# A change to a kernel

A Trainium2 kernel in raw Bass. Each change is traced through the code before it is run; then its result is given, and at the end why.

## The inputs

From the reference program:

~~~python
D_MODEL = 1024
BATCH = 1
SEQ = 128
DEPTH = 2
DEC_BATCH = 1
DEC_SEQ = 512
PAST_LEN = 128
GRID_W = 64
POS_BASE = 10000.0
N_EVEN = (DEPTH + 1) // 2
N_ODD = DEPTH // 2
N_DIR = 2
A_HEADS = 12
A_HEAD_DIM = 64
D_A = A_HEADS * A_HEAD_DIM
DECAY_LORA = 64
AAA_LORA = 64
GATE_LORA = 128
B_GROUPS = 4
B_GROUP_DIM = 64
D_B = B_GROUPS * B_GROUP_DIM
D_C = 512
CONV_WIDTH = 31
D_HEADS = 4
D_HEAD_DIM = 128
D_D = D_HEADS * D_HEAD_DIM
CHUNK = 128
N_EXPERTS = 16
D_EXPERT = 1024
EC_FACTOR = 2
RMS_EPS = 1e-6
LN_EPS = 1e-5
GN_EPS = 64e-5
kernel_name = 'hybrid_rwkv7_fnet_conformer_gmlp_ec_moe_diffusion_step'
~~~

The reference program's inputs, by name, type and shape:

~~~text
x_prompt: float32 [1, 128, 1024]
x_sample: float32 [1, 512, 1024]
state_wkv: float32 [1, 1, 2, 12, 64, 64]
c: float32 [1, 1024]
c_ctx: float32 [1024]
mod_w: float32 [2, 1024, 6144]
mod_b: float32 [2, 6144]
norm_mix: float32 [2, 1024]
norm_ffn: float32 [2, 1024]
final_norm: float32 [1024]
ev_w_in: float32 [1, 1024, 2560]
ev_w_out: float32 [1, 1024, 1024]
ev_mu_rkv: float32 [1, 3, 768]
ev_mu_wag: float32 [1, 3, 1024]
ev_w0: float32 [1, 2, 768]
ev_w1: float32 [1, 2, 1024, 64]
ev_w2: float32 [1, 2, 64, 768]
ev_a0: float32 [1, 2, 768]
ev_a1: float32 [1, 2, 1024, 64]
ev_a2: float32 [1, 2, 64, 768]
ev_g1: float32 [1, 1024, 128]
ev_g2: float32 [1, 128, 768]
ev_k_k: float32 [1, 768]
ev_k_a: float32 [1, 768]
ev_r_k: float32 [1, 12, 64]
ev_gn_w: float32 [1, 768]
ev_gn_b: float32 [1, 768]
od_w_in: float32 [1, 1024, 2048]
od_w_out: float32 [1, 1024, 1024]
od_conv_w: float32 [1, 31, 512]
od_conv_b: float32 [1, 512]
od_cln_g: float32 [1, 512]
od_cln_b: float32 [1, 512]
od_vln_g: float32 [1, 512]
od_vln_b: float32 [1, 512]
od_w_s: float32 [1, 4, 128, 128]
od_b_s: float32 [1, 4, 128]
moe_router: float32 [2, 1024, 16]
moe_router_b: float32 [2, 16]
moe_w_gate: float32 [2, 16, 1024, 1024]
moe_w_up: float32 [2, 16, 1024, 1024]
moe_w_down: float32 [2, 16, 1024, 1024]
~~~

## The kernel

This version passes the check below. Parts that the changes do not touch are left out, as marked.

~~~python
from contextlib import ExitStack, contextmanager
import numpy as np
import concourse.bass as bass
from concourse import mybir
ALU = mybir.AluOpType
ACT = mybir.ActivationFunctionType
AX = mybir.AxisListType
F32 = mybir.dt.float32
F32R = mybir.dt.float32r
U8 = mybir.dt.uint8
U32 = mybir.dt.uint32
P = 128
D = 1024
KC = D // P
NS, NP = 512, 128
T = NS + NP
NT = T // P
ST = NS // P
SEGS = ((0, 0, NS), (1, NS, T))
HP = 6
HD = 64
E = 16
CAPS, CAPP = 2 * NS // E, 2 * NP // E
# ... lines 24 to 26 left out
EXPH = float(np.exp(-0.5))
# ... lines 28 to 30 left out
for _name, _w in (("mod_b", 96), ("norm_mix", 16), ("norm_ffn", 16), ("final", 8), ("mu_wag", 24), ("cond", 16),
                  ("conv_w", 4 * TAPS), ("conv_b", 4), ("cln_g", 4), ("cln_b", 4), ("vln_g", 4), ("vln_b", 4)):
    VEC[_name] = (_n, _n + _w)
    _n += _w
# ... lines 35 to 41 stand in the diff
NKEEP = CST["rsel"][1]
HPV = dict(mu=0, w0=3, a0=5, k_k=7, k_a=8, r_k=9, gn_w=10, gn_b=11)
NHPV = 12
def bcast(ap, axis, n):
    ap = ap.unsqueeze(axis)
    shape = list(ap.shape)
    shape[axis] = n
    return ap.broadcast_to(shape)
def build(nc, t):
    ctx = ExitStack()
    with ctx:
        def sb(name, shape, dt=F32):
            return ctx.enter_context(nc.sbuf_tensor(name, shape, dt))
        lasting, passing = {}, {}
        scope = []
        def sem(name):
            if name.startswith(("slab", "act_done", "dve_done", "pool_done", "sp_done", "pe_done", "swdma")):
                if name not in lasting:
                    lasting[name] = ctx.enter_context(nc.semaphore(name))
                return lasting[name]
            if name not in passing:
                passing[name] = scope[-1].enter_context(nc.semaphore(name))
            return passing[name]
# ... lines 65 to 72 left out
        x = sb("x", [P, KC, T])
        h = sb("h", [P, KC, T])
        vec = sb("vec", [P, NVEC])
        cst = sb("cst", [P, NKEEP])
        mod = sb("mod", [P, 2, 6, KC, 2])
        gain = sb("gain", [P, 4, KC, 2])
        mean1024 = sb("mean1024", [P, P])
        mean512 = sb("mean512", [P, P])
# ... lines 81 to 86 stand in the diff
        def pair(q):
            return psf[:, q * 1024:q * 1024 + T]
        def token_sums(q):
            return ps[:, 2 * q + 1, 384:384 + NT]
        def square_x(act, m):
            act.wait_ge(sem("x_ready"), 1).then_inc(sem("x_ready"), -1)
            if m == 4:
                act.wait_ge(sem("xsq_used"), 1).then_inc(sem("xsq_used"), -1)
            act.activation(h[:, m % 4], x[:, m], ACT.Square).then_inc(sem("xsq_ready"), 1)
        def sum_x(pe, k, q=3):
            pe.wait_ge(sem("xsq_ready"), 4).then_inc(sem("xsq_ready"), -4)
            for a, b in ((0, NS), (NS, T)):
                for i in range(4):
                    last = pe.matmul(pair(q)[32 * i:32 * i + 32, a:b], mean1024[:, 0:32], h[:, i, a:b], start=k == 0, stop=k == 1, tile_position=(0, 32 * i))
            if k == 0:
# ... lines 102 to 107 stand in the diff
        def turn_sums(pe, q=3):
            pe.wait_ge(sem("xsums_copied"), 1).then_inc(sem("xsums_copied"), -1)
            for tt in range(NT):
                last = pe.matmul(token_sums(q)[:, tt:tt + 1], h[:, 4, tt * P:(tt + 1) * P], C("rsel")[:, 0:1], start=True, stop=True)
            return last
        def keep_busy(pe, bank, n):
            for _ in range(n):
                pe.matmul(ps[:, bank, 0:P], ident, ident, start=True, stop=True)
# ... lines 116 to 118 left out
        def C(name):
            lo, hi = CST[name]
            return cst[:, lo:hi] if hi <= NKEEP else work["tables"][:, lo - NKEEP:hi - NKEEP]
# ... lines 122 to 135 left out
        ident = C("ident")
        for name in [f"slab{n}" for n in range(8)] + ["slab_free"] + ["act_done", "dve_done", "pool_done", "sp_done", "pe_done"]:
            sem(name)
        act_done, dve_done, pool_done, sp_done = (sem(e + "_done") for e in ("act", "dve", "pool", "sp"))
        @contextmanager
        def mixer_memory(layer):
            with ExitStack() as mem:
                mix = mem.enter_context(nc.sbuf_tensor(f"mix_{layer}", [P, KC, T], F32))
                lora = mem.enter_context(nc.sbuf_tensor(f"lora_{layer}", [P, 3, T], F32))
                tables = mem.enter_context(nc.sbuf_tensor(f"tables_{layer}", [P, NCST - NKEEP], F32))
                m8 = mem.enter_context(nc.sbuf_tensor(f"m8_{layer}", [P, LEVELS, 2, 2 * HD], U8))
                size = 32416
                area = mem.enter_context(nc.sbuf_tensor(f"wk_{layer}", [P, size], F32))
                work.update(area=area, size=size, mix=mix, lora=lora, tables=tables, m8=m8)
                yield
                work.clear()
        RAW = 6
        @contextmanager
        def expert_memory(layer):
            with ExitStack() as mem:
                def tile(name, shape, dt=F32):
                    work[name] = mem.enter_context(nc.sbuf_tensor(f"{name}_{layer}", shape, dt))
                tile("raw", [P, RAW, 4, D])
# ... lines 159 to 164 stand in the diff
                work.update(area=work["raw"][:, RAW - 1:].rearrange("p a c n -> p (a c n)"), size=4 * D)
                yield
                work.clear()
        def root_rates(act, q=3):
            act.activation(tokstat[:, 0], token_sums(q), ACT.Sqrt, bias=eps[:, 0:1]).then_inc(sem("ms_root"), 1)
        def token_rates(dve):
            dve.wait_ge(sem("ms_root"), 1).then_inc(sem("ms_root"), -1)
            dve.reciprocal(tokstat[:, 1], tokstat[:, 0]).then_inc(sem("rate_ready"), 1)
        def spread_rates(pe):
            pe.wait_ge(sem("rate_ready"), 1).then_inc(sem("rate_ready"), -1)
            for tt in range(NT):
                last = pe.matmul(pair(0)[:, tt * P:(tt + 1) * P], bcast(tokstat[:, 1, tt], 1, P), ident, start=True, stop=True)
            last.then_inc(sem("spread"), 1)
        def scale_x(dve, l, n):
            dve.wait_ge(sem("spread"), 1).then_inc(sem("spread"), -1)
            def prompt(c):
                dve.wait_ge(sem("scaled_d"), 1).then_inc(sem("scaled_d"), -1)
                dve.tensor_scalar(h[:, c, NS:T], h[:, c, NS:T], gain[:, 2 * l + n, c, 1:2], mod[:, l, 3 * n, c, 1:2], ALU.mult, ALU.add).then_inc(sem("h_prompt"), 1)
            for c in range(KC):
                dve.tensor_tensor(h[:, c, 0:NS], x[:, c, 0:NS], pair(0)[:, 0:NS], ALU.mult).then_inc(sem("scaled"), 1)
                dve.tensor_tensor(h[:, c, NS:T], x[:, c, NS:T], pair(0)[:, NS:T], ALU.mult).then_inc(sem("scaled_d"), 1)
                if c:
                    prompt(c - 1)
            prompt(KC - 1)
        def shift_x(act, l, n):
            for c in range(KC):
                act.wait_ge(sem("scaled"), 1).then_inc(sem("scaled"), -1)
                act.activation(h[:, c, 0:NS], h[:, c, 0:NS], ACT.Identity, scale=gain[:, 2 * l + n, c, 0:1], bias=mod[:, l, 3 * n, c, 0:1]).then_inc(sem("h_sample"), 1)
        def norm(l, n, prefetch=None):
            with stage() as block:
                @block.scalar
                def _(act):
                    root_rates(act)
                    if n is not None:
                        shift_x(act, l, n)
                        act.wait_ge(sem("h_sample"), KC).then_inc(sem("h_sample"), -KC)
                @block.tensor
                def _(pe):
# ... lines 203 to 205 left out
                def _(dve):
                    token_rates(dve)
                    if n is not None:
                        scale_x(dve, l, n)
                        dve.wait_ge(sem("h_prompt"), KC).then_inc(sem("h_prompt"), -KC)
# ... lines 211 to 215 left out
                def _(sp):
# ... lines 217 to 228 left out
        def first_weights():
            cv = Carve(PAIR0[0])
# ... lines 231 to 243 left out
        def load_mods(sp, n):
            sp.wait_ge(sem("slab_free"), 1).then_inc(sem("slab_free"), -1)
            l, part, k = n // 12, n // 2 % 6, n % 2
            sp.dma_start(mod_ring()[:, n % RING], t["mod_w"][l, k * 512:(k + 1) * 512, part * D:(part + 1) * D].rearrange("(c p) n -> p c n", p=P)).then_inc(sem(f"slab{n % RING}"), 16)
        def mod_slab(pe, n):
# ... lines 249 to 258 left out
            if final:
                pe.drain().then_inc(sem("rows_ready"), 1)
        def mod_turn(pe, parts, bank=6):
# ... lines 262 to 266 left out
        def copy_rows(act):
            act.wait_ge(sem("rows_ready"), 1).then_inc(sem("rows_ready"), -1)
            act.activation(mod_rows(), psf[:, 6 * 512:8 * 512], ACT.Copy).then_inc(sem("rows_copied"), 1)
        def take_mods(dve, a, b, bank=6):
            dve.wait_ge(sem("mod_done"), 1).then_inc(sem("mod_done"), -1)
            out = mod[:, :, :, :, :].rearrange("p l s j r -> p (l s) j r")[:, a:b]
            bias = V("mod_b").rearrange("p (s j) -> p s j", j=KC)[:, a:b]
            got = ps[:, bank, 0:2 * KC * (b - a)].rearrange("p (j s r) -> p s j r", j=KC, r=2)
# ... lines 275 to 279 left out
        def take_gain(dve, l, n):
            part, g = ((1, "norm_mix"), (4, "norm_ffn"))[n]
# ... lines 282 to 284 left out
        def opening():
            mix, lora = work["mix"], work["lora"]
            cv = Carve()
# ... lines 288 to 291 left out
            cv = Carve(PAIR0[1])
# ... lines 293 to 301 left out
            dft64 = C("dft64")
            halves = ((0, NS), (NS, T))
            SUMS = 2
            with stage() as block:
                @block.sync
                def _(sp):
# ... lines 308 to 310 left out
                    sp.dma_start(work["tables"][:, :], t["cst"][:, NKEEP:]).then_inc(sem("const_in"), 16)
# ... lines 312 to 331 left out
                def _(pool):
# ... lines 333 to 354 left out
                def _(pe):
                    def channels(c):
                        pe.wait_ge(sem("h_sample"), 1).then_inc(sem("h_sample"), -1)
                        pe.wait_ge(sem("h_prompt"), 1).then_inc(sem("h_prompt"), -1)
# ... lines 359 to 419 left out
                def _(act):
                    def done(*names):
                        act.wait_ge(act_done, 1).then_inc(act_done, -1)
                        for name in names:
                            act.sem_inc(sem(name), 1)
# ... lines 425 to 453 left out
                def _(dve):
                    def done(n=1):
                        dve.wait_ge(dve_done, n).then_inc(dve_done, -n)
# ... lines 457 to 460 left out
                        dve.sem_inc(sem("h_prompt"), 1)
# ... lines 462 to 512 left out
        def even_heads():
            mix, lora, wk = work["mix"], work["lora"], work["area"]
# ... lines 515 to 522 left out
            wg = ca(P)
# ... lines 524 to 549 left out
            headones = C("headones")
            eye64 = C("eye64")
            tri = C("tri").rearrange("p (z n) -> p z n", z=2)
# ... lines 553 to 568 left out
            with stage() as block:
                @block.sync
                def _(sp):
# ... lines 572 to 617 left out
                def _(pe):
# ... lines 619 to 878 left out
                def _(act):
                    def done(*names):
                        act.wait_ge(act_done, 1).then_inc(act_done, -1)
                        for name in names:
                            act.sem_inc(sem(name), 1)
# ... lines 884 to 1028 left out
                def _(pool):
# ... lines 1030 to 1033 left out
                    with pool.Fori(0, HP) as i:
                        for s in (K, Q, VV):
                            src, out = raw[:, place[s]], shf[:, place[s]]
# ... lines 1037 to 1052 left out
                def _(dve):
                    def done(n=1):
                        dve.wait_ge(dve_done, n).then_inc(dve_done, -n)
# ... lines 1056 to 1079 left out
                    def shift(s):
                        src, out = raw[:, place[s]], shf[:, place[s]]
# ... lines 1082 to 1184 left out
                    def old_states():
                        dve.wait_ge(sem("state_in"), 16).then_inc(sem("state_in"), -16)
                        for hh in range(2):
                            lo, hi = hh * HD, hh * HD + HD
                            dve.tensor_scalar(s0[lo:hi, 0, 0, lo:hi], stin[lo:hi, 0], ec[lo:hi, 0, 0:1], None, ALU.mult).then_inc(dve_done, 1)
                            dve.tensor_scalar(s0[lo:hi, 1, ST - 1, lo:hi], stin[lo:hi, 1], ec[lo:hi, 1, ST - 1:ST], None, ALU.mult).then_inc(dve_done, 1)
                        dve.tensor_tensor(ecc[:, 0, 1:ST], ec[:, 0, 0:ST - 1], ec[:, 0, 1:ST], ALU.mult).then_inc(dve_done, 1)
                        dve.tensor_tensor(ecc[:, 1, 0:ST - 1], ec[:, 1, 0:ST - 1], ec[:, 1, 1:ST], ALU.mult).then_inc(dve_done, 1)
# ... lines 1193 to 1195 left out
                    def heads(i, following):
                        n = 0
                        for tt in range(NT):
                            for z in range(2):
                                for hh in range(2):
                                    dve.wait_ge(sem("mat_ready"), 1).then_inc(sem("mat_ready"), -1)
                                    dve.tensor_tensor(mat[:, tt, z, hh].rearrange("p k n -> p (k n)"), ps[:, 4 + (n + 2) % 4], tri[:, z], ALU.mult).then_inc(sem("mat_read"), 1)
# ... lines 1203 to 1221 left out
                        def advance(j):
# ... lines 1223 to 1225 left out
                            dve.tensor_tensor(stmp[:, 0:2], ps[:, 4, 0:2 * P].rearrange("p (u n) -> p u n", u=2), cells_of(s0f, j), ALU.add).then_inc(dve_done, 1)
                            done()
                            for z, nx in ((0, j + 1), (1, ST - 2 - j)):
                                dve.scalar_tensor_tensor(s0[:, z, nx], stmp[:, z], ecc[:, z, nx:nx + 1], headones, ALU.mult, ALU.mult).then_inc(dve_done, 1)
                            done(2)
                            dve.sem_inc(sem("s0_ready"), 1)
                            if j == 0:
                                for hh in range(2):
                                    lo, hi = hh * HD, hh * HD + HD
                                    for z in range(2):
                                        dve.tensor_scalar(sout[lo:hi, z], ps[lo:hi, 4, (2 + z) * P + lo:(2 + z) * P + hi], ec[lo:hi, z, ST:ST + 1], None, ALU.mult).then_inc(dve_done, 1)
# ... lines 1237 to 1280 left out
                    shift(Q)
# ... lines 1282 to 1284 left out
                    shift(VV)
# ... lines 1286 to 1291 left out
                        heads(i, True)
                    heads(HP - 1, False)
        def out_proj(l):
# ... lines 1295 to 1300 stand in the diff
                    for m in range(KC):
                        if m < 2:
                            last = out_chunk(pe, m, HP - 1, False, True)
                        else:
                            if m % 2 == 0:
# ... lines 1306 to 1320 stand in the diff
                        square_x(act, m)
# ... lines 1322 to 1329 stand in the diff
                        dve.wait_ge(dve_done, 2).then_inc(dve_done, -2)
                        dve.sem_inc(sem("out_read"), 1)
# ... lines 1332 to 1359 stand in the diff
                def _(pool):
                    pool.memset(zero, 0.0).then_inc(pool_done, 1)
                    pool.memset(idx[:, E:], 0).then_inc(pool_done, 1)
                    pool.memset(val[:, E:], 0.0).then_inc(pool_done, 1)
                    pool.memset(left, -1.0).then_inc(pool_done, 1)
                    pool.memset(vi, 0.0).then_inc(pool_done, 1)
# ... lines 1366 to 1407 stand in the diff
                        last = pe.matmul(ps[CAPS:CAP, 4, k * E:(k + 1) * E], vi[32:32 + E, k, 0:CAPP], ident[32:32 + E, 32:32 + E], start=True, stop=True, tile_position=(32, 64))
# ... lines 1409 to 1437 stand in the diff
                    dve.tensor_tensor(lg, lg, bcast(mx, 2, E), ALU.subtract).then_inc(sem("lg_ready"), 1)
                    dve.wait_ge(sem("exp_done"), 1).then_inc(sem("exp_done"), -1)
                    dve.tensor_reduce(mx, aff, AX.X, ALU.add).then_inc(dve_done, 1)
                    done()
                    dve.reciprocal(mx, mx).then_inc(dve_done, 1)
                    done()
                    dve.tensor_tensor(aff, aff, bcast(mx, 2, E), ALU.mult).then_inc(sem("aff_ready"), 1)
                    dve.wait_ge(sem("left_ready"), 1).then_inc(sem("left_ready"), -1)
                    dve.wait_ge(sem("affT_ready"), 1).then_inc(sem("affT_ready"), -1)
                    dve.tensor_copy(left[0:E], ps[0:E, 5]).then_inc(dve_done, 1)
                    dve.tensor_copy(left[32:32 + E, 0:NP], ps[32:32 + E, 6, 0:P]).then_inc(dve_done, 1)
                    done(2)
                    for n in range(CAPS // 8):
                        top = 48 if n < CAPP // 8 else E
# ... lines 1452 to 1459 left out
                    dve.tensor_copy(vi[0:E, 0], pick[0:E]).then_inc(dve_done, 1)
                    dve.tensor_scalar(vi[32:32 + E, 0, 0:CAPP], pick[32:32 + E, 0:CAPP], float(NS), None, ALU.add).then_inc(dve_done, 1)
# ... lines 1462 to 1464 left out
                    dve.tensor_copy(idx[:, 0:E], ps[0:CAP, 4, 0:E]).then_inc(dve_done, 1)
                    dve.tensor_scalar(val[:, 0:E], ps[0:CAP, 4, E:2 * E], 0.5, None, ALU.mult).then_inc(dve_done, 1)
                    done(2)
        def load_raw(sp, l, i, n):
            name, ee = (("moe_w_gate", 0), ("moe_w_up", 0), ("moe_w_gate", 1), ("moe_w_up", 1), ("moe_w_down", 0), ("moe_w_down", 1))[n // 2]
            w = t[name][l].rearrange("(q e) (k c p) n -> q e k p c n", e=2, k=2, p=P)
            src = w[i, ee, n % 2] if isinstance(i, int) else w[bass.ds(i, 1), ee, n % 2].rearrange("a p c n -> p (a c) n")
            sp.dma_start(work["raw"][:, n % RAW], src).then_inc(sem(f"slab{n % RAW}"), 16)
        def experts(l):
# ... lines 1474 to 1496 left out
            with stage() as block:
                @block.sync
                def _(sp):
# ... lines 1500 to 1517 left out
                def _(pool):
                    fetched = [l * (E // 2 + 1) * 16] * 2
                    added = l * E * 16
                    def fetch(ee, e):
                        pool.indirect_dma_start(xtok[:, ee], None, t["hrow"][:, :], bass.IndirectOffsetOnAxis(idx[:, e:e + 1], 0)).then_inc(sem(f"swdma_x{ee}"), 16)
# ... lines 1523 to 1552 left out
                def _(pe):
# ... lines 1554 to 1630 left out
                def _(act):
# ... lines 1632 to 1635 left out
                    def take_y(ee):
# ... lines 1637 to 1640 left out
                        for q in range(4):
                            act.activation(ys[CAPS:CAP, ee, 256 * q:256 * q + 256], ps[32 * q:32 * q + CAPP, bank_of(DOWN, ee) + 1, 0:256], ACT.Copy).then_inc(act_done, 1)
# ... lines 1643 to 1645 left out
                    def tanh_gate(ee):
                        act.wait_ge(sem("acc_ready"), 2).then_inc(sem("acc_ready"), -2)
                        act.activation(th, spread(bank_of(GATE, ee)), ACT.Tanh, scale=0.5).then_inc(sem("tanh_ready"), 1)
                    def copy_hid(ee):
                        act.wait_ge(sem("samples_turned"), 1).then_inc(sem("samples_turned"), -1)
                        act.activation(hid_slots(XS[ee])[0], turned_hid(4 * ee)[0], ACT.Copy).then_inc(sem("hT_ready"), 1)
# ... lines 1652 to 1672 left out
                def _(dve):
                    def two_experts(which):
                        dve.tensor_copy(half, vals[:, which]).then_inc(dve_done, 1)
                        dve.wait_ge(dve_done, 1).then_inc(dve_done, -1)
                        for ee in range(2):
                            dve.wait_ge(sem("tanh_ready"), 1).then_inc(sem("tanh_ready"), -1)
                            dve.scalar_tensor_tensor(th, th, 1.0, spread(bank_of(GATE, ee)), ALU.add, ALU.mult).then_inc(dve_done, 1)
# ... lines 1680 to 1699 left out
                    for m in range(KC):
                        dve.wait_ge(sem("sum_ready"), 1).then_inc(sem("sum_ready"), -1)
                        for r, a, b in SEGS:
                            dve.scalar_tensor_tensor(x[:, m, a:b], pair(m % 3)[:, a:b], mod[:, l, 5, m, r:r + 1], x[:, m, a:b], ALU.mult, ALU.add).then_inc(dve_done, 1)
# ... lines 1704 to 1711 left out
        def odd_mixer():
            PADW = 15
            W = T + 4 * PADW
            WO = W - 2 * PADW
# ... lines 1716 to 1719 left out
            cv = Carve()
            vn = cv(4, T)
            cv = Carve(4 * T + 4 * KC * 512)
# ... lines 1723 to 1731 left out
            cw = cv(4, TAPS)
            half = cv(2, 4)
# ... lines 1734 to 1736 left out
            turned = lambda q: (q + 1) % 3
            place = lambda q: pair(turned(q) if q < 3 else q)
            out_place = lambda m: (2, 0, 1, 3, 2, 0, 1, 2)[m]
            def seg(ap, off):
                return ap[:, 0:NS], ap[:, off:off + NP]
            both = ((0, NS), (NS, T))
            with stage() as block:
                @block.sync
                def _(sp):
# ... lines 1746 to 1751 stand in the diff
                @block.tensor
                def _(pe):
                    reader = []
# ... lines 1755 to 1761 left out
                    def tile(m, by, ready):
                        q = take(by)
                        for a, b in both:
                            for c in range(KC):
                                last = pe.matmul(place(q)[:, a:b], win[:, m // 4, c, m % 4 * P:(m % 4 + 1) * P], h[:, c, a:b], start=c == 0, stop=c == KC - 1)
                        last.then_inc(sem(ready), 1)
                    def mean(c, src, tag):
# ... lines 1769 to 1788 left out
                    keep_busy(pe, 0, 5)
                    spread_rates(pe)
                    pe.wait_ge(sem("slab5"), 16).then_inc(sem("slab5"), -16)
                    first = take("act"), take("act")
                    for c in range(KC):
                        pe.wait_ge(sem("h_sample"), 1).then_inc(sem("h_sample"), -1)
                        pe.wait_ge(sem("h_prompt"), 1).then_inc(sem("h_prompt"), -1)
                        for m, q in zip((B, B + 1), first):
                            for a, b in both:
                                last = pe.matmul(place(q)[:, a:b], win[:, m // 4, c, m % 4 * P:(m % 4 + 1) * P], h[:, c, a:b], start=c == 0, stop=c == KC - 1)
                            if c == KC - 1:
# ... lines 1800 to 1805 stand in the diff
                    tile(V_ + 1, "act", "tile_vu")
                    tile(B + 2, "act", "tile_b")
                    tile(A + 2, "dve", "tile_a")
# ... lines 1809 to 1811 left out
                    vs = lambda c: (vn[:, c, 0:NS], vn[:, c, NS:T])
                    sqs = lambda c: (sq[:, c % 2, 0:NS], sq[:, c % 2, NS:T])
                    for c in range(4):
                        mean(c, vs(c), "v")
# ... lines 1816 to 1863 left out
                            if c == 3:
                                last.then_inc(sem("out_ready"), 1)
                    for m in range(4, KC):
# ... lines 1867 to 1877 stand in the diff
                        act.wait_ge(sem("tile_b"), 1).then_inc(sem("tile_b"), -1)
                        if c >= 2:
                            act.wait_ge(sem("th_used"), 1).then_inc(sem("th_used"), -1)
                        act.activation(th[:, c % 2], place((0, 1, 0, 1)[c]), ACT.Tanh, scale=0.5).then_inc(act_done, 1)
# ... lines 1882 to 1904 left out
                    def roots(tag):
                        act.wait_ge(sem(tag + "sq_used"), 1).then_inc(sem(tag + "sq_used"), -1)
                        act.wait_ge(sem(tag + "sq_mean"), 1).then_inc(sem(tag + "sq_mean"), -1)
                        act.activation(root, place(3), ACT.Sqrt, bias=eps[:, 1:2]).then_inc(act_done, 1)
# ... lines 1909 to 1926 left out
                    for c in range(4):
                        act.wait_ge(sem("v_scaled"), 1).then_inc(sem("v_scaled"), -1)
                        act.activation(vn[:, c], vn[:, c], ACT.Identity, scale=V("vln_g", c, c + 1), bias=V("vln_b", c, c + 1)).then_inc(act_done, 1)
# ... lines 1930 to 1932 left out
                    for k, tts in enumerate(((0, 1), (2, 3), (4,))):
                        act.wait_ge(sem("vtok_ready"), 1).then_inc(sem("vtok_ready"), -1)
                        act.activation(vtok[:, tts[0]:tts[-1] + 1], ps[:, 2 * turned(k):2 * turned(k) + len(tts)], ACT.Copy).then_inc(act_done, 1)
# ... lines 1936 to 1942 left out
                    for c in range(4):
                        act.wait_ge(sem("c_scaled"), 1).then_inc(sem("c_scaled"), -1)
                        act.activation(acc[:, c], acc[:, c], ACT.Identity, scale=half[:, 0, c:c + 1], bias=half[:, 1, c:c + 1]).then_inc(act_done, 1)
# ... lines 1946 to 1957 left out
                def _(pool):
# ... lines 1959 to 1962 left out
                def _(dve):
                    token_rates(dve)
                    scale_x(dve, 1, 0)
                    dve.tensor_scalar(cw, V("conv_w").rearrange("p (c k) -> p c k", c=4), 0.5, None, ALU.mult).then_inc(dve_done, 1)
                    dve.tensor_scalar(half[:, 0], V("cln_g"), 0.5, None, ALU.mult).then_inc(dve_done, 1)
                    dve.tensor_scalar(half[:, 1], V("cln_b"), 0.5, None, ALU.mult).then_inc(dve_done, 1)
# ... lines 1969 to 1974 stand in the diff
                        if c == 3:
                            dve.sem_inc(sem("ab_done"), 1)
                        dve.wait_ge(sem("th_ready"), 1).then_inc(sem("th_ready"), -1)
                        for (a, b), s in zip(both, seg(xp[:, c, PADW:W - PADW], OFF)):
                            dve.scalar_tensor_tensor(s, th[:, c % 2, a:b], 1.0, place((2, 0, 1, 2)[c])[:, a:b], ALU.add, ALU.mult).then_inc(dve_done, 1)
# ... lines 1980 to 1982 left out
                    def taps(c, first, last):
                        for k in range(first, last):
                            src = xp[:, c, k:k + WO]
# ... lines 1986 to 1988 left out
                            if k == 0:
                                dve.tensor_scalar(to, src, cw[:, c, 0:1], V("conv_b", c, c + 1), ALU.mult, ALU.add).then_inc(sem("tap"), 1)
                            elif k == 1:
                                dve.tensor_scalar(to, src, cw[:, c, 1:2], None, ALU.mult).then_inc(sem("tap"), 1)
                            else:
                                dve.scalar_tensor_tensor(to, src, cw[:, c, k:k + 1], to, ALU.mult, ALU.add).then_inc(sem("tap"), 1)
                        if last == TAPS:
                            dve.wait_ge(sem("tap"), 2).then_inc(sem("tap"), -2)
                            dve.tensor_tensor(acc[:, c], acc[:, c], acc2, ALU.add).then_inc(dve_done, 1)
# ... lines 1998 to 2007 left out
                    def inverse(tag):
                        dve.wait_ge(sem(tag + "_root"), 1).then_inc(sem(tag + "_root"), -1)
                        dve.reciprocal(rp, root).then_inc(dve_done, 1)
                        dve.wait_ge(dve_done, 1).then_inc(dve_done, -1)
                    def scale(dst, tag, c):
# ... lines 2013 to 2023 left out
                    def mix_c(c):
                        dve.wait_ge(sem("tho_ready"), 1).then_inc(sem("tho_ready"), -1)
                        for (a, b), s in zip(both, cd(c)):
                            dve.scalar_tensor_tensor(mix[:, c, a:b], tho[:, c % 2, a:b], 1.0, s, ALU.add, ALU.mult).then_inc(dve_done, 1)
                        dve.wait_ge(dve_done, 2).then_inc(dve_done, -2)
                        dve.sem_inc(sem("tho_used"), 1)
                        dve.sem_inc(sem("mix_ready"), 1)
                    vd = lambda c: (vn[:, c, 0:NS], vn[:, c, NS:T])
# ... lines 2032 to 2037 stand in the diff
                    taps(3, 0, 18)
                    inverse("v")
                    for c in range(4):
                        scale(vd, "v", c)
# ... lines 2042 to 2048 left out
                    for c in range(4):
                        scale(cd, "c", c)
                    for c in range(4):
                        mix_c(c)
                    for m in range(KC):
                        dve.wait_ge(sem("out_ready"), 1).then_inc(sem("out_ready"), -1)
                        for r, a, b in SEGS:
                            dve.scalar_tensor_tensor(x[:, m, a:b], place(out_place(m))[:, a:b], mod[:, 1, 2, m, r:r + 1], x[:, m, a:b], ALU.mult, ALU.add).then_inc(dve_done, 1)
# ... lines 2057 to 2077 left out
def _constants():
    p = np.arange(P)
    cst = np.zeros((P, NCST), np.float32)
    def put(name, a):
        lo, hi = CST[name]
# ... lines 2083 to 2089 stand in the diff
    put("dft64", np.concatenate([np.kron(two, np.cos(ang)), np.kron(two, -np.sin(ang))], axis=1))
    freq = (1.0 / (np.float32(10000.0) ** (np.arange(256, dtype=np.float32) / np.float32(256)))).astype(np.float32)
    ar = (freq[:, None] * np.arange(8, dtype=np.float32)[None]).astype(np.float32)
    ac = (freq[:, None] * np.arange(64, dtype=np.float32)[None]).astype(np.float32)
    row = np.concatenate([np.sin(ar), np.cos(ar)]).reshape(4, P, 8).transpose(1, 0, 2)
    col = np.concatenate([np.sin(ac), np.cos(ac)]).reshape(4, P, 64).transpose(1, 0, 2)
    put("posrow", row)
    put("poscol", col)
    s, t = p[:, None], p[None, :]
    tri = np.stack([np.concatenate([s < t, s <= t] * 2, axis=1), np.concatenate([s > t, s >= t] * 2, axis=1)], axis=1)
    put("tri", tri)
    put("eye64", np.tile(np.eye(HD), (2, 1)))
    put("sel", np.tile(np.eye(32)[:, 0:20], (4, 1)))
# ... lines 2103 to 2112 left out
        both = np.stack([np.cos(a), np.sin(a)], axis=1) / np.sqrt(n * 64.0)
# ... lines 2114 to 2116 left out
def kernel(**inputs):
# ... lines 2118 to 2150 left out
    t["hrow"] = nc.dram_tensor("hrow", (T, D), F32).ap()
# ... lines 2152 to 2158 left out
~~~

## The check

Each version is built for the chip and then run in the instruction-level simulator with its race detector on. The run must end, and the outputs must be finite and agree with the reference within bounds. A version can fail by a data race, a semaphore race, a deadlock, NaN or inf, wrong values, a read of memory that it has not written, or a refusal by the build. The simulator fills memory that was never written with NaN and refuses most reads of bytes that still belong to an earlier tile.

## Change 1, to the kernel above

~~~diff
--- before.py
+++ after.py
@@ -35,7 +35,7 @@
 NVEC = _n
 CST = {}
 _n = 0
-for _name, _w in (("ident", 128), ("headones", 128), ("rsel", 16), ("dft64", 256), ("posrow", 32), ("poscol", 256), ("tri", 1024), ("eye64", 64), ("sel", 20)):
+for _name, _w in (("ident", 128), ("headones", 128), ("rsel", E + 1), ("dft64", 256), ("posrow", 32), ("poscol", 256), ("tri", 1024), ("eye64", 64), ("sel", 20)):
     CST[_name] = (_n, _n + _w)
     _n += _w
 NCST = _n
@@ -81,6 +81,7 @@
         ones = sb("ones", [P, P])
         eps = sb("eps", [P, 3])
         tokstat = sb("tokstat", [P, 2, NT])
+        route_bias = sb("route_bias", [P, NT, E])
         work = {}
         ps = ctx.enter_context(nc.psum_tensor("ps", [P, 8, 512], F32))
         psf = ps[:, :, :].rearrange("p b n -> p (b n)")
@@ -102,6 +103,77 @@
                 last.then_inc(sem("xsq_used"), 1)
             else:
                 pe.drain().then_inc(sem("xsums_ready"), 1)
+        def routing_weights():
+            tables = work["tables"]
+            return tables[:, 0:KC * 64].rearrange("p (c r e) -> p c r e", c=KC, r=2), tables[:, KC * 64:KC * 64 + 32]
+        def routing_scratch():
+            flat = work["lora"][:, :, :].rearrange("p s n -> p (s n)")
+            return (flat[:, 0:KC * E].rearrange("p (c e) -> p c e", c=KC), flat[:, 128:128 + E],
+                    flat[:, 256:512].rearrange("p (r e c) -> p r e c", r=2, e=E), flat[:, 512:512 + 2 * E].rearrange("p (r e) -> p r e", r=2))
+        def load_router(sp, l):
+            wr, br, _, _ = routing_scratch()
+            sp.dma_start(wr, t["router"][l].rearrange("(c p) n -> p c n", p=P)).then_inc(sem("wr_in"), 16)
+            sp.dma_start(br, t["router_b"][l]).then_inc(sem("wr_in"), 16)
+        def fold_router(dve, l):
+            wr, br, parts, shifted = routing_scratch()
+            wg, mean = routing_weights()
+            dve.memset(work["tables"][:, 0:KC * 64 + 32], 0.0).then_inc(dve_done, 1)
+            dve.wait_ge(dve_done, 1).then_inc(dve_done, -1)
+            dve.memset(mean[:, E:], 1.0 / D).then_inc(dve_done, 1)
+            dve.wait_ge(sem("wr_in"), 32).then_inc(sem("wr_in"), -32)
+            for r in range(2):
+                dve.tensor_tensor(wg[:, :, r, 0:E], wr, bcast(gain[:, 2 * l + 1, :, r], 2, E), ALU.mult).then_inc(dve_done, 1)
+                dve.tensor_tensor(parts[:, r], wr.rearrange("p c e -> p e c"), bcast(mod[:, l, 3, :, r], 1, E), ALU.mult).then_inc(dve_done, 1)
+            dve.wait_ge(dve_done, 5).then_inc(dve_done, -5)
+            dve.tensor_reduce(shifted, parts, AX.X, ALU.add).then_inc(sem("wr_folded"), 1)
+        def sum_router(pe):
+            pe.wait_ge(sem("wr_folded"), 1).then_inc(sem("wr_folded"), -1)
+            pe.matmul(ps[:, 7, 256:256 + 2 * E], ones[:, :], routing_scratch()[3].rearrange("p r e -> p (r e)"), start=True, stop=True).then_inc(sem("bias_summed"), 1)
+        def keep_route_bias(dve):
+            got = ps[:, 7, 256:256 + 2 * E].rearrange("p (r e) -> p r e", r=2)
+            br = routing_scratch()[1]
+            dve.wait_ge(sem("bias_summed"), 1).then_inc(sem("bias_summed"), -1)
+            dve.tensor_tensor(route_bias[:, 0:ST], bcast(got[:, 0], 1, ST), bcast(br, 1, ST), ALU.add).then_inc(dve_done, 1)
+            dve.tensor_tensor(route_bias[:, ST], got[:, 1], br, ALU.add).then_inc(dve_done, 1)
+            dve.wait_ge(dve_done, 2).then_inc(dve_done, -2)
+            dve.sem_inc(sem("bias_kept"), 1)
+        def route_sums():
+            return ps[:, 7, 384:384 + NT * (E + 1)].rearrange("p (t e) -> p t e", t=NT)
+        def route_add(pe, i, w, src, seg, start=False, stop=False):
+            a, b = seg
+            return pe.matmul(pair(3)[32 * i:32 * i + 32, a:b], w, src[:, a:b], start=start, stop=stop, tile_position=(0, 32 * i))
+        def sum_and_route_first(pe):
+            wg, mean = routing_weights()
+            pe.wait_ge(sem("bias_kept"), 1).then_inc(sem("bias_kept"), -1)
+            pe.wait_ge(sem("xsq_ready"), 4).then_inc(sem("xsq_ready"), -4)
+            for r, a, b in SEGS:
+                for i in range(4):
+                    last = route_add(pe, i, mean, h[:, i], (a, b), start=True)
+            last.then_inc(sem("xsq_used"), 1)
+            for r, a, b in SEGS:
+                for i in range(4):
+                    route_add(pe, i, wg[:, i, r], x[:, i], (a, b), stop=i == 3 and r == 1)
+        def sum_and_route_next(pe):
+            wg, mean = routing_weights()
+            pe.wait_ge(sem("xsq_ready"), 3).then_inc(sem("xsq_ready"), -3)
+            for r, a, b in SEGS:
+                for i in range(3):
+                    route_add(pe, i, mean, h[:, i], (a, b))
+            for r, a, b in SEGS:
+                for i in range(3):
+                    route_add(pe, i, wg[:, 4 + i, r], x[:, 4 + i], (a, b), stop=(i, r) not in ((0, 0), (1, 1), (2, 1)))
+        def sum_and_route_last(pe):
+            wg, mean = routing_weights()
+            pe.wait_ge(sem("xsq_ready"), 1).then_inc(sem("xsq_ready"), -1)
+            route_add(pe, 0, wg[:, 7, 0], x[:, 7], (0, NS), stop=True)
+            route_add(pe, 3, mean, h[:, 3], (0, NS), stop=True)
+            route_add(pe, 1, wg[:, 7, 1], x[:, 7], (NS, T), stop=True)
+            route_add(pe, 2, mean, h[:, 3], (NS, T), stop=True)
+            pe.drain().then_inc(sem("xsums_ready"), 1)
+        def turn_route(pe):
+            pe.wait_ge(sem("xsums_copied"), 1).then_inc(sem("xsums_copied"), -1)
+            for tt in range(NT):
+                pe.matmul(route_sums()[:, tt], h[:, 4, tt * P:(tt + 1) * P], C("rsel"), start=True, stop=True)
         def copy_sums(act, q=3):
             act.wait_ge(sem("xsums_ready"), 1).then_inc(sem("xsums_ready"), -1)
             act.activation(h[:, 4], pair(q), ACT.Copy).then_inc(sem("xsums_copied"), 1)
@@ -159,6 +231,8 @@
                 tile("xs0", [P, KC, CAPS + 32])
                 tile("xs1", [P, KC, CAPS + 32])
                 tile("rows", [P, NT, D])
+                tile("diag", [P, 2, KC, P])
+                tile("shift", [P, 2, D])
                 tile("idx", [CAP, E + 2], U32)
                 tile("pick", [48, CAPS], U32)
                 tile("val", [CAP, E + 2])
@@ -1295,6 +1369,7 @@
             with stage() as block:
                 @block.sync
                 def _(sp):
+                    load_router(sp, l)
                     sp.dma_start(x[:, :, :], t["xsave"].rearrange("(c p) n -> p c n", p=P)).then_inc(sem("x_back"), 16)
                 @block.tensor
                 def _(pe):
@@ -1306,15 +1381,17 @@
                                 pe.wait_ge(sem(f"slab{m // 2}"), 16).then_inc(sem(f"slab{m // 2}"), -16)
                             if m >= 4:
                                 pe.wait_ge(sem("out_read"), 2 if m == 4 else 1).then_inc(sem("out_read"), -2 if m == 4 else -1)
+                            if m == 4:
+                                sum_router(pe)
                             for c in range(KC):
                                 last = out_chunk(pe, m, c, c == 0, c == KC - 1)
                         last.then_inc(sem("out_ready"), 1)
                         if m == KC - 2:
-                            sum_x(pe, 0)
+                            sum_and_route_first(pe)
+                    sum_and_route_next(pe)
                     pe.wait_ge(sem("out_read"), 3).then_inc(sem("out_read"), -3)
-                    keep_busy(pe, 0, 6)
-                    sum_x(pe, 1)
-                    turn_sums(pe)
+                    sum_and_route_last(pe)
+                    turn_route(pe)
                 @block.scalar
                 def _(act):
                     for m in range(KC):
@@ -1322,8 +1399,11 @@
                     copy_sums(act)
                 @block.vector
                 def _(dve):
+                    fold_router(dve, l)
                     dve.wait_ge(sem("x_back"), 16).then_inc(sem("x_back"), -16)
                     for m in range(KC):
+                        if m == 4:
+                            keep_route_bias(dve)
                         dve.wait_ge(sem("out_ready"), 1).then_inc(sem("out_ready"), -1)
                         for r, a, b in SEGS:
                             dve.scalar_tensor_tensor(x[:, m, a:b], pair(OUT_AT[m])[:, a:b], mod[:, l, 2, m, r:r + 1], x[:, m, a:b], ALU.mult, ALU.add).then_inc(dve_done, 1)
@@ -1332,28 +1412,25 @@
                         dve.sem_inc(sem("x_ready"), 1)
         def norm_route(l, prefetch):
             idx, val, pick, hrow = work["idx"], work["val"], work["pick"], work["rows"]
+            diag, shift = work["diag"], work["shift"]
             cv = Carve()
-            wr = cv(KC, E)
-            br = cv(E)
             aff = cv(NT, E)
             lg = cv(NT, E)
             mx = cv(NT)
+            warm = cv(1)
             left = cv(NS, parts=48)
             vi = cv(2, CAPS, parts=48)
             m8v = vi[:, 1]
-            part = cv(T)
             zero = cv(D)
             with stage() as block:
                 @block.sync
                 def _(sp):
-                    sp.dma_start(wr, t["router"][l].rearrange("(c p) n -> p c n", p=P)).then_inc(sem("wr_in"), 16)
-                    sp.dma_start(br, t["router_b"][l]).then_inc(sem("br_in"), 16)
                     prefetch(sp)
                     sp.wait_ge(sem("zero_ready"), 1).then_inc(sem("zero_ready"), -1)
                     for tt in range(NT):
                         sp.dma_start(t["ysum"][tt * P:(tt + 1) * P, :], zero).then_inc(sem("rows_out"), 16)
                     for tt in range(NT):
-                        sp.wait_ge(sem("hrow_ready"), 2).then_inc(sem("hrow_ready"), -2)
+                        sp.wait_ge(sem("hrow_ready"), 1).then_inc(sem("hrow_ready"), -1)
                         sp.dma_start(t["hrow"][tt * P:(tt + 1) * P, :], hrow[:, tt]).then_inc(sem("rows_out"), 16)
                     sp.wait_ge(sem("rows_out"), 32 * NT).then_inc(sem("rows_out"), -32 * NT)
                 @block.gpsimd
@@ -1366,42 +1443,35 @@
                     pool.wait_ge(pool_done, 5).then_inc(pool_done, -5)
                     pool.sem_inc(sem("zero_ready"), 1)
                     pool.sem_inc(sem("left_ready"), 1)
+                    for r in range(2):
+                        pool.tensor_tensor(diag[:, r], bcast(ident, 1, KC), bcast(gain[:, 2 * l + 1, :, r], 2, P), ALU.mult).then_inc(sem("diag_ready"), 1)
+                    pool.wait_ge(sem("shift_kept"), 4).then_inc(sem("shift_kept"), -4)
+                    for tt in range(NT):
+                        pool.wait_ge(sem("hrow_scaled"), 2).then_inc(sem("hrow_scaled"), -2)
+                        pool.tensor_tensor(hrow[:, tt], hrow[:, tt], shift[:, tt // ST], ALU.add).then_inc(sem("hrow_ready"), 1)
                 @block.tensor
                 def _(pe):
-                    keep_busy(pe, 0, 5)
-                    spread_rates(pe)
-                    keep_busy(pe, 5, 8)
-                    pe.wait_ge(sem("wr_in"), 16).then_inc(sem("wr_in"), -16)
-                    pe.wait_ge(sem("part_zero"), 1).then_inc(sem("part_zero"), -1)
-                    for c in range(KC):
-                        q = c % 4
-                        pe.wait_ge(sem("h_sample"), 1).then_inc(sem("h_sample"), -1)
-                        pe.wait_ge(sem("h_prompt"), 1).then_inc(sem("h_prompt"), -1)
-                        for a, b in ((0, NS), (NS, T)):
-                            pe.matmul(pair(1)[32 * q:32 * q + E, a:b], wr[:, c], h[:, c, a:b], start=c < 4, stop=c >= 4, tile_position=(0, 32 * q))
-                    pe.drain().then_inc(sem("part_ready"), 1)
-                    keep_busy(pe, 5, 3)
-                    pe.wait_ge(sem("part_copied"), 1).then_inc(sem("part_copied"), -1)
-                    for tt in range(NT):
-                        last = pe.matmul(ps[:, 4, tt * E:(tt + 1) * E], part[:, tt * P:(tt + 1) * P], C("rsel"), start=True, stop=True)
-                    last.then_inc(sem("logits_ready"), 1)
-                    def turn_h(n):
-                        if n >= 4:
-                            pe.wait_ge(sem("hrow_read"), 1).then_inc(sem("hrow_read"), -1)
+                    def turn_shift(n):
                         for k in range(4):
-                            tt, c = n // 2, 4 * (n % 2) + k
-                            last = pe.transpose(ps[:, n % 4, k * P:(k + 1) * P], h[:, c, tt * P:(tt + 1) * P], ident)
-                        last.then_inc(sem("htok_ready"), 1)
+                            last = pe.matmul(ps[:, n, k * P:(k + 1) * P], bcast(mod[:, l, 3, 4 * (n % 2) + k, n // 2], 1, P), ident, start=True, stop=True)
+                        last.then_inc(sem("turned"), 1)
+                    def turn_x(n):
+                        tt = n // 2
+                        pe.wait_ge(sem("turned_read"), 1).then_inc(sem("turned_read"), -1)
+                        for k in range(4):
+                            c = 4 * (n % 2) + k
+                            last = pe.matmul(ps[:, n % 4, k * P:(k + 1) * P], x[:, c, tt * P:(tt + 1) * P], diag[:, tt // ST, c], start=True, stop=True)
+                        last.then_inc(sem("turned"), 1)
                     for n in range(4):
-                        turn_h(n)
-                    keep_busy(pe, 5, 8)
+                        turn_shift(n)
                     pe.wait_ge(sem("aff_ready"), 1).then_inc(sem("aff_ready"), -1)
                     for tt in range(ST):
                         pe.transpose(ps[0:E, 5, tt * P:(tt + 1) * P], aff[:, tt], ident)
                     pe.matmul(ps[32:32 + E, 6, 0:P], aff[:, ST], ident, start=True, stop=True, tile_position=(0, 32)).then_inc(sem("affT_ready"), 1)
-                    for n in range(4, 10):
-                        turn_h(n)
-                    pe.wait_ge(sem("hrow_read"), 4).then_inc(sem("hrow_read"), -4)
+                    pe.wait_ge(sem("diag_ready"), 2).then_inc(sem("diag_ready"), -2)
+                    for n in range(10):
+                        turn_x(n)
+                    pe.wait_ge(sem("turned_read"), 4).then_inc(sem("turned_read"), -4)
                     pe.wait_ge(sem("picked"), 1).then_inc(sem("picked"), -1)
                     for k in range(2):
                         pe.transpose(ps[0:CAPS, 4, k * E:(k + 1) * E], vi[0:E, k], ident[0:E, 0:E])
@@ -1409,29 +1479,32 @@
                     last.then_inc(sem("chosen_ready"), 1)
                 @block.scalar
                 def _(act):
-                    root_rates(act)
-                    shift_x(act, l, 1)
-                    act.wait_ge(sem("part_ready"), 1).then_inc(sem("part_ready"), -1)
-                    act.activation(part, pair(1), ACT.Copy).then_inc(sem("part_copied"), 1)
+                    act.activation(tokstat[:, 0], route_sums()[:, :, E], ACT.Sqrt, bias=eps[:, 0:1]).then_inc(sem("ms_root"), 1)
+                    act.activation(warm, eps[:, 0:1], ACT.Exp)
+                    act.wait_ge(sem("lg_ready"), 1).then_inc(sem("lg_ready"), -1)
+                    act.activation(aff, lg, ACT.Exp).then_inc(sem("exp_done"), 1)
+                    for n in range(4):
+                        act.wait_ge(sem("turned"), 1).then_inc(sem("turned"), -1)
+                        act.activation(shift[:, n // 2, 512 * (n % 2):512 * (n % 2) + 512], ps[:, n], ACT.Copy).then_inc(act_done, 1)
+                        act.wait_ge(act_done, 1).then_inc(act_done, -1)
+                        act.sem_inc(sem("turned_read"), 1)
+                        act.sem_inc(sem("shift_kept"), 1)
                     for n in range(10):
-                        act.wait_ge(sem("htok_ready"), 1).then_inc(sem("htok_ready"), -1)
-                        act.activation(hrow[:, n // 2, 512 * (n % 2):512 * (n % 2) + 512], ps[:, n % 4], ACT.Copy).then_inc(act_done, 1)
+                        act.wait_ge(sem("turned"), 1).then_inc(sem("turned"), -1)
+                        act.activation(hrow[:, n // 2, 512 * (n % 2):512 * (n % 2) + 512], ps[:, n % 4], ACT.Identity, scale=tokstat[:, 1, n // 2:n // 2 + 1]).then_inc(act_done, 1)
                         act.wait_ge(act_done, 1).then_inc(act_done, -1)
-                        act.sem_inc(sem("hrow_read"), 1)
-                        act.sem_inc(sem("hrow_ready"), 1)
-                        if n == 0:
-                            act.wait_ge(sem("lg_ready"), 1).then_inc(sem("lg_ready"), -1)
-                            act.activation(aff, lg, ACT.Exp).then_inc(sem("exp_done"), 1)
+                        act.sem_inc(sem("turned_read"), 1)
+                        act.sem_inc(sem("hrow_scaled"), 1)
                 @block.vector
                 def _(dve):
                     def done(n=1):
                         dve.wait_ge(dve_done, n).then_inc(dve_done, -n)
-                    dve.memset(pair(1), 0.0).then_inc(sem("part_zero"), 1)
-                    token_rates(dve)
-                    scale_x(dve, l, 1)
-                    dve.wait_ge(sem("br_in"), 16).then_inc(sem("br_in"), -16)
-                    dve.wait_ge(sem("logits_ready"), 1).then_inc(sem("logits_ready"), -1)
-                    dve.tensor_tensor(lg, ps[:, 4, 0:NT * E].rearrange("p (t e) -> p t e", t=NT), bcast(br, 1, NT), ALU.add).then_inc(dve_done, 1)
+                    dve.wait_ge(sem("ms_root"), 1).then_inc(sem("ms_root"), -1)
+                    dve.reciprocal(tokstat[:, 1], tokstat[:, 0]).then_inc(dve_done, 1)
+                    done()
+                    dve.tensor_tensor(lg, route_sums()[:, :, 0:E], bcast(tokstat[:, 1], 2, E), ALU.mult).then_inc(dve_done, 1)
+                    done()
+                    dve.tensor_tensor(lg, lg, route_bias[:, :, :], ALU.add).then_inc(dve_done, 1)
                     done()
                     dve.tensor_reduce(mx, lg, AX.X, ALU.max).then_inc(dve_done, 1)
                     done()
@@ -1746,6 +1819,7 @@
                     load_odd(sp)
                     sp.dma_start(ws, t["ws"].rearrange("p (h n) -> p h n", h=4)).then_inc(sem("ws_in"), 16)
                     sp.dma_start(bs, t["bs"].rearrange("a (h n) -> a h n", h=4)).then_inc(sem("ws_in"), 16)
+                    load_router(sp, 1)
                     sp.wait_ge(sem("ab_done"), 1).then_inc(sem("ab_done"), -1)
                     for q in range(4):
                         sp.dma_start(wout[:, q], t["od_w_out"][:, q * 256:(q + 1) * 256].rearrange("(c p) n -> p c n", p=P)).then_inc(sem("wout_in"), 16)
@@ -1800,6 +1874,7 @@
                                 last.then_inc(sem("tile_b"), 1)
                     pe.wait_ge(sem("slab4"), 16).then_inc(sem("slab4"), -16)
                     tile(A, "dve", "tile_a")
+                    sum_router(pe)
                     tile(A + 1, "dve", "tile_a")
                     pe.wait_ge(sem("slab7"), 16).then_inc(sem("slab7"), -16)
                     tile(V_, "act", "tile_vu")
@@ -1867,11 +1942,12 @@
                         n = 2 if m == KC - 1 else 1
                         pe.wait_ge(sem("dve_read"), n).then_inc(sem("dve_read"), -n)
                         if m == KC - 1:
-                            sum_x(pe, 0)
+                            sum_and_route_first(pe)
                         out(m, out_place(m), (4, 5, 6, 7, 0, 1, 2, 3), True).then_inc(sem("out_ready"), 1)
+                    sum_and_route_next(pe)
                     pe.wait_ge(sem("dve_read"), 3).then_inc(sem("dve_read"), -3)
-                    sum_x(pe, 1)
-                    turn_sums(pe)
+                    sum_and_route_last(pe)
+                    turn_route(pe)
                 @block.scalar
                 def _(act):
                     def tanh_b(c):
@@ -1969,6 +2045,7 @@
                     dve.memset(acc, 0.0).then_inc(dve_done, 1)
                     dve.wait_ge(dve_done, 4).then_inc(dve_done, -4)
                     dve.sem_inc(sem("half_ready"), 1)
+                    fold_router(dve, 1)
                     dve.wait_ge(sem("xp_zero"), 1).then_inc(sem("xp_zero"), -1)
                     def prep(c):
                         dve.wait_ge(sem("tile_a"), 1).then_inc(sem("tile_a"), -1)
@@ -2032,6 +2109,8 @@
                     cd = lambda c: seg(acc[:, c], OFF)
                     for c in range(3):
                         prep(c)
+                        if c == 0:
+                            keep_route_bias(dve)
                         taps(c, 0, TAPS)
                     centre(vd, "v")
                     prep(3)
@@ -2083,7 +2162,7 @@
         cst[:, lo:hi] = np.asarray(a, np.float32).reshape(P, hi - lo)
     put("ident", np.eye(P))
     put("headones", (p[:, None] // HD == p[None, :] // HD))
-    put("rsel", np.tile(np.eye(32)[:, 0:E], (4, 1)))
+    put("rsel", np.tile(np.eye(32)[:, 0:E + 1], (4, 1)))
     m = np.arange(64)
     ang = 2 * np.pi * ((m[:, None] * m[None, :]) % 64) / 64
     two = np.eye(2)
~~~

### Trace

1. The diff, in order.
- `rsel` becomes 17 columns wide, so `NKEEP` is 273. A lasting `route_bias` [P,5,16] is added.
- Helpers: the weights go in `tables[:, 0:544]` and the scratch in `lora`. Bias sums go to bank 7 at 256:288, and route sums to bank 7 at 384:469. New semaphores are `wr_in`, `wr_folded`, `bias_summed` and `bias_kept`.
- Expert memory gains `diag` and `shift`.
- `out_proj` and `odd_mixer` call the fold, the bias sum and the three-part accumulation in pair 3.
- `norm_route` no longer computes `h`. PE turns `x` through `diag`, ACT scales it, and Pool adds `shift`.
- The constant `rsel` is widened to match.

2. Constants and scratch. `eye(32)[:, 0:17]` tiled four times is [128,17], which fits `put`. `tables` has 256+32+256+1024+64+20 = 1652 columns. The new region ends at 544, exactly where `tri` begins, so it covers `dft64`, `posrow` and `poscol`. The printed user of `dft64` is `opening`, an earlier stage. In `lora` (1920 floats) the pieces are 0:128, 128:144, 256:512 and 512:544, which are disjoint.

3. Space. The mixer phase is the tight one. Lasting tensors, padded to 32 bytes: `x` and `h` 40960, `vec` about 1312 if the printed names are all of it, `cst` 1120, `mod` 768, `gain` 256, means and ones 1536, `eps` 32, `tokstat` 64, `route_bias` 320, total 46368. Mixer: 20480+7680+6624+129664 = 164448, plus `m8` at 256 bytes per level. Seven levels would give 212608 of about 212,800. `LEVELS` is left out, so the margin is thin but the new growth is only about 350 bytes. Expert memory: 98304+6144+20480+16384 plus about 400, well below the mixer total.

4. `fold_router` counts. The first memset is waited on alone. Then one memset and four multiplies give 5, matched by `wait_ge(dve_done, 5)`. `wr_in` receives 16+16 and is waited on at 32, so only full completion passes. Shapes are [P,8,16] for `wg[:, :, r, 0:E]` and [P,16,8] for `parts`. The reduce that raises `wr_folded` follows the wait, so PE sees finished `wg` and `mean`. `mean` is zero in 0:16 and 1/1024 in 16:32.

5. Accumulation groups. Does every strip and segment start and stop once? All eight start in the first part. Strip 3 prompt stops there. The next part stops (1,0), (2,0) and (0,1). The last part stops (0,0), (3,0), (1,1) and (2,1). Squares of chunk 7 go to strip 3 for samples and strip 2 for the prompt; weights of chunk 7 go to strips 0 and 1. `rsel` adds all four strips, so placement does not alter the sum. The Trainium skill's PSUM page states that the written bits are cleared per bank and quadrant: strips lie in separate quadrants and the segments in banks 6 and 7, so no start harms another open group.

6. `xsq_ready` takes 4, 3 and 1, total 8. ACT cannot pass m=4 before `xsq_used`, raised after the mean matmuls have read `h` 0..3. Each `xsq_ready` follows ACT's wait on `x_ready`, which DVE raises after its writes, so PE's new reads of `x` are ordered as well. `x[:,7]` is read only after the eighth square.

7. Bank 7 in `out_proj`. Can `sum_router` write bank 7 while DVE reads an output in pair 3? At m=4 two outputs have been read. `OUT_AT` is left out. The cumulative waits for m=4..7 are 2, 3, 4, 5. The old `sum_x` used pair 3 after m=6 with four reads waited, so only m=0..3 may occupy it. Had m=3 held it, reuse would need 1, 2, 3; the tight reading of 2, 3, 4 puts pair 3 under m=0 or m=1, already read. This is inference, and a residual risk remains. `keep_route_bias` comes after m=3 on DVE, and PE returns to pair 3 only after `bias_kept`.

8. Bank 7 in `odd_mixer`. Tiles rotate over three places; the fourth is bank pair 6 and 7. Order is B:0, B+1:1, A:2, A+1:0, V:1, V+1:2, B+2:0. Could `mean` overwrite the bias before DVE reads it? B+2 reuses the place of A+1, which DVE reads in `prep(1)`, after `keep_route_bias`. `mean` comes later still on PE. The body of `take` is omitted, but the `prep` and `tanh_b` places agree with this rotation. At the end m=7 has waited for five reads, including m=3 in pair 3, before the first part starts. Whether the odd stage uses `lora` or `tables` elsewhere is in omitted lines.

9. Deadlock between DVE and PE? DVE folds before waiting for a tile; PE finishes tile A before waiting for `wr_folded`; DVE needs only A and then `bias_summed`. In `out_proj`, DVE clears m=0..3 without m=4. Neither forms a cycle.

10. Values. Logits are rate·(x·(gain·wr)) + shift·wr + br. `ones` sums `shifted` over partitions, and `route_bias[:, ST]` takes the prompt row. `route_sums` ends at 469 of 512, and column 16 feeds the root. `turn_route` waits for the copy of pair 3 to `h[:,4]`; clearing bits afterward leaves data alone.

11. `norm_route` counts. `turned` has 4+10 increments and 14 waits. `turned_read` has 14 increments and 10+4 waits. Bank n%4 is reused one full read later: n=0 waits for shift 0, n=9 for x 5. `shift_kept` is 4 against 4; `hrow_scaled` is 10 in twos; `hrow_ready` is 5 in ones. `diag_ready` is 2.

12. Operands. `bcast(mod...)` against `ident` yields the channel row on every token partition. x-transposed times a diagonal gives token rows scaled per channel, and tt=4 selects r=1. ACT reads `tokstat[:,1]` after `lg_ready`, behind DVE's completed reciprocal. Pool touches only SBUF, as the skill's GPSIMD page demands. `warm` is written and never read, and its input `eps` is old.

13. PE waits on `aff_ready` before the turns, while ACT performs the Exp before its shift copies, so the routing chain never depends on them. Banks 5 and 6 for the affinity transposes are distinct from bank 7, read earlier by ACT and then by DVE in order.

14. No followed chain ends in a fault. The riskiest new access is `sum_router` in bank 7 at m=4, closed by the `out_read` wait of 2 as far as its pattern reveals `OUT_AT`; next come the narrow space margin and unseen uses of `lora`. The expectation is that the run completes with matching outputs.

Verdict before the run: it passes the check (chance of passing: 77 in 100).

### Result

The version passed the check. It also gave the right result on a Trainium2 chip.

## Why change 1 passed

A near version failed with a data race:

~~~text
PsumBankConflict: PSUM bank conflict (core 0): PE WRITE(ps) and the earlier DVE READ(ps) both use PSUM bank 7, partitions 0-31, and nothing orders them: the earlier instruction is DVE instruction #974 and engine PE is only synchronized with DVE instructions through #970.
Prior Instruction I-10551 : DVE TensorTensor out=[dt.float32@route_bias_set+64:[[80, 128], [1, 16]]] in=[dt.float32@ps_set+3856:[[4096, 128], [1, 16]], dt.float32@lora_0_set+128:[[1920, 128], [1, 16]]] op=AluOpType.add  update:S[dve_done]++1
[cut]
~~~

From that version to this one:

~~~diff
--- before.py
+++ after.py
@@ -137,4 +137,5 @@
             dve.tensor_tensor(route_bias[:, ST], got[:, 1], br, ALU.add).then_inc(dve_done, 1)
             dve.wait_ge(dve_done, 2).then_inc(dve_done, -2)
+            dve.sem_inc(sem("bias_kept"), 1)
         def route_sums():
             return ps[:, 7, 384:384 + NT * (E + 1)].rearrange("p (t e) -> p t e", t=NT)
@@ -144,4 +145,5 @@
         def sum_and_route_first(pe):
             wg, mean = routing_weights()
+            pe.wait_ge(sem("bias_kept"), 1).then_inc(sem("bias_kept"), -1)
             pe.wait_ge(sem("xsq_ready"), 4).then_inc(sem("xsq_ready"), -4)
             for r, a, b in SEGS:
@@ -1380,9 +1382,9 @@
                             if m >= 4:
                                 pe.wait_ge(sem("out_read"), 2 if m == 4 else 1).then_inc(sem("out_read"), -2 if m == 4 else -1)
+                            if m == 4:
+                                sum_router(pe)
                             for c in range(KC):
                                 last = out_chunk(pe, m, c, c == 0, c == KC - 1)
                         last.then_inc(sem("out_ready"), 1)
-                        if m == 4:
-                            sum_router(pe)
                         if m == KC - 2:
                             sum_and_route_first(pe)
@@ -1401,5 +1403,5 @@
                     dve.wait_ge(sem("x_back"), 16).then_inc(sem("x_back"), -16)
                     for m in range(KC):
-                        if m == 5:
+                        if m == 4:
                             keep_route_bias(dve)
                         dve.wait_ge(sem("out_ready"), 1).then_inc(sem("out_ready"), -1)
~~~

The new access most easily broken is the bias sum in PSUM bank 7. PE writes `ps[:, 7, 256:256 + 2 * E]`, DVE reads it twice in `keep_route_bias`, and PE later reopens bank 7 for the prompt segment of pair 3 in `sum_and_route_first`. The columns differ, but the simulator's message and the PSUM skill page both judge by bank and partitions, so PE needs an order after DVE's last read.

That order is `dve.sem_inc(sem("bias_kept"), 1)`, raised after `dve.wait_ge(dve_done, 2)`, and `pe.wait_ge(sem("bias_kept"), 1)` at the head of `sum_and_route_first`. The near version lacked both. Its message names a PE write and DVE instruction #974, whose output `route_bias_set+64` and input `ps_set+3856` (7·512 + 256 + 16) are the second add, `route_bias[:, ST]` from `got[:, 1]`. PE was synchronized only through #970. The PE instruction is not named; the first mean matmul on (NS, T) is likely, since the handshake guards it.

The near version also placed `sum_router` after the m=4 chunk and `keep_route_bias` at m == 5. Now the sum is issued before the m=4 chunk, and DVE keeps the bias before waiting for m=4's output. Whether the handshake alone would have sufficed was not run.

The trace in hindsight. The forecast was right. Step 7 decided it: "PE returns to pair 3 only after `bias_kept`" is the order the near version lacked. Its claim that m=0 or m=1 held pair 3 rested on the omitted `OUT_AT`; the pass settles that the write at m=4 was ordered, not which chunk held it.

Step 8 relied on omitted `take`; its rotation has no reported conflict. Step 3 guessed seven levels, and the build settles only that the space fits. Step 2 and step 8 left unseen uses of `tables` and `lora`; the pass leaves no fault from them.

Step 13 is false in "the routing chain never depends on them": PE issues `turn_shift` for n=0 to 3 before waiting on `aff_ready`, so the affinity transposes follow those 16 matmuls. They need no `turned_read`, hence no deadlock. The end of the routing chain depends on the ACT copies too: PE waits for the last four `turned_read` before it waits on `picked` and issues the transposes behind `chosen_ready`.

Three smaller slips had no effect. Step 1 lists `wr_in` among the new semaphores, but the old `norm_route` already used it. Step 3 gives `vec` about 1312 bytes; with 31 taps the printed widths add up to 320 floats, or 1280 bytes. Step 9 says that DVE needs only A, but `prep(0)` also waits on `th_ready`, which ACT raises from tile B; PE issues that tile before A, so no cycle follows.

To carry over. When a small matmul result is placed in spare columns of a PSUM bank that PE later reuses, check that PE waits for the other engine's last read of that bank, even where the columns are disjoint.
